# A change to a kernel

A Trainium2 kernel in raw Bass. Each change is traced through the code before it is run; then its result is given, and at the end why.

## The inputs

From the reference program:

~~~python
D_MODEL = 1024
BATCH = 1
SEQ = 256
DEPTH = 2
CHUNK = 64
N_A_LAYERS = DEPTH // 2
N_B_LAYERS = DEPTH - N_A_LAYERS
GMLP_BLOCK = 128
GMLP_WIDTH = D_MODEL
GMLP_GROUPS = 8
GMLP_GROUP_DIM = GMLP_WIDTH // GMLP_GROUPS
N_HEADS = 16
HEAD_DIM = D_MODEL // N_HEADS
LEFT_CHUNKS = 8
BAND = (LEFT_CHUNKS + 1) * CHUNK
PAD = LEFT_CHUNKS * CHUNK
REL_CLIP = 128
REL_SIZE = 2 * REL_CLIP + 1
D_FF = ((8 * D_MODEL // 3 + 127) // 128) * 128
CONV_WIDTH = 3
EPS = 1e-6
NEG_INF = -1e30
HEAD_DIM_2 = 64
N_HEADS_2 = D_MODEL // HEAD_DIM_2
FOX_HEADS = N_HEADS_2 // 2
SWA_HEADS = N_HEADS_2 - FOX_HEADS
SWA_KV_HEADS = max(1, SWA_HEADS // 4)
SWA_WINDOW = 128
Q_BLOCK = 128
DSA_HEADS = N_HEADS_2
DSA_KV_HEADS = max(1, DSA_HEADS // 4)
IDX_HEADS = 8
IDX_DIM = 64
DSA_TOPK_MAX = 256
D_FF_2 = 2816
N_EXPERTS = 8
TOP_K = 2
D_FF_EXPERT = 1408
ROPE_THETA = 10000.0
NORM_EPS = 1e-6
N_EVEN = (DEPTH + 1) // 2
N_ODD = DEPTH // 2
EVEN_IN = sum(EVEN_SPLITS)
ODD_IN = sum(ODD_SPLITS)
def setup_inputs(seed=0):
    out = dict(first_inputs(seed))
    for name, value in second_inputs(seed + 1).items():
        if name != "x":
            out[name + "_2"] = value
    return out
def setup_inputs(seed=0):
    import zlib
    import numpy as np
    out = dict(_drawn_inputs(seed))
    spreads = {}
    factors = {'a_v_norm_g': 3.639,
     'a_b_s': 3.695,
     'kv_norm_g': 4.077,
     'b_norm_g': 8.0,
     'f_conv_b': 3.828,
     'e_norm_mix_2': 3.711,
     'e_sinks_2': 6.449,
     'o_norm_mix_2': 3.004,
     'o_router_b_2': 20.397,
     'o_norm_ffn_2': 3.457}
    for name, (base, spread) in spreads.items():
        noise = np.random.default_rng([zlib.crc32(name.encode()), seed]).standard_normal(out[name].shape)
        drawn = base * np.exp(spread * noise) if base else spread * noise
        out[name] = __import__('jax').numpy.asarray(drawn.astype(out[name].dtype))
    for name, factor in factors.items():
        out[name] = (out[name] * factor).astype(out[name].dtype)
    return out
~~~

## The kernel

This version passes the check below. Parts that the changes do not touch are left out, as marked.

~~~python
from contextlib import ExitStack
import concourse.bass as bass
from concourse import mybir
F32 = mybir.dt.float32
F32R = mybir.dt.float32r
I32 = mybir.dt.int32
U32 = mybir.dt.uint32
ALU = mybir.AluOpType
ACT = mybir.ActivationFunctionType
AXX = mybir.AxisListType.X
P = 128
D = 1024
S = 256
NT = S // P
KT = D // P
DH = 64
NH = D // DH
FF = 2816
FK = FF // P
FE = 1408
NE = 8
W = 512
SLOT = 2048
RAW = 6
SPL = 6
LEAD = 3
AHEAD = 2
MORE = 3
EXP = 18
# ... lines 30 to 56 left out
C_AB = C_BS + KT
# ... lines 58 to 70 left out
        self.width, self.kind, self.q, self.at, self.qat, self.ada = [], [], [], {}, {}, []
        self.nq = 0
        def add(widths, behind=()):
# ... lines 74 to 118 left out
class Tally:
    def __init__(self):
        self.n, self.per, self.i = {}, {}, None
    def up(self, name, k=1):
        self.n[name] = self.n.get(name, 0) + k
        return self(name)
# ... lines 125 to 127 left out
    def loop(self, i, **per):
        self.i, self.per, self.start = i, per, dict(self.n)
# ... lines 130 to 135 left out
def build_program(nc, x_in, cols_in, rows_in, c_in, vg_in, fg1_in, fg_in, pos_in, ws_in, toep_in, rw_in, stream_in, out):
    PL = Plan()
    AT, QAT = PL.at, PL.qat
    ctx = ExitStack()
    with ctx:
        def sb(name, shape, dt=F32):
            return ctx.enter_context(nc.sbuf_tensor(name, shape, dt))
        sems = {}
        def sem(name):
            if name not in sems:
                sems[name] = ctx.enter_context(nc.semaphore(name))
            return sems[name]
        def low(q):
            return wlo[:, PL.s_of[q] % RAW, :]
        with nc.sbuf_tensor("ahi", [P, FK, S], F32R) as ahi, nc.sbuf_tensor("alo", [P, FK, S], F32R) as alo:
            pass
        af = sb("attn_scratch", [P, FK * S])[:, :]
        lf = sb("head_scratch", [P, FK * S])[:, :]
        h = sb("h", [P, NT, D])
        xhi = sb("xhi", [P, KT, S], F32R)
        xlo = sb("xlo", [P, KT, S], F32R)
        with nc.sbuf_tensor("wlo", [P, RAW, SLOT], F32R) as wlo:
            pass
        raw = sb("raw", [P, RAW, SLOT])
        whi = sb("whi", [P, SPL, SLOT], F32R)
        gates = sb("gates", [P, 2, D])
        ident = sb("ident", [P, P])
        ones = sb("ones", [P, P])
# ... lines 164 to 169 left out
        scl2 = sb("scl", [P, 2, 2, KT])
        shf2 = sb("shf", [P, 2, 2, KT])
        gcol = sb("gcol", [P, 2, 2, KT])
        c_row = sb("c_row", [P, D])
        st = sb("st", [P, 64])
        cosT = sb("cosT", [P, NT, DH // 2])
        sinT = sb("sinT", [P, NT, DH // 2])
        posi = sb("posi", [P, NT], I32)
        ps = ctx.enter_context(nc.psum_tensor("ps", [P, 8, 512], F32))
# ... lines 179 to 187 stand in the diff
        g2 = sb("g2", [P, NT, 4])
# ... lines 189 to 194 stand in the diff
        to = tok[:, 0:NT * O_IN].rearrange("p (t d) -> p t d", t=NT)
        xT_c = tok[:, 2 * NT * D:3 * NT * D].rearrange("p (k s) -> p k s", k=KT)
        ab = tok[:, 2048:3072].rearrange("p (t c) -> p t c", t=NT)
        conv = tok[:, 3072:4096].rearrange("p (f s) -> p f s", f=4)
        sg = tok[:, 4096:4608].rearrange("p (f s) -> p f s", f=2)
        bias = af[:, 0:NH * S].rearrange("p (h k) -> p h k", h=NH)
# ... lines 201 to 226 left out
        gt = af[:, 3968:4480].rearrange("p (t k) -> p t k", t=NT)
        eq = af[:, 4480:4992].rearrange("p (t k) -> p t k", t=NT)
        dsab = score
        rws = af[:, 0:KT * NE].rearrange("p (k e) -> p k e", k=KT)
# ... lines 231 to 243 stand in the diff
        def pair(n, w=W):
            return ps[:, 2 * n:2 * n + 2, 0:w]
        def trb(b):
            return ps[:, 6 + b, :].rearrange("p (k s) -> p k s", k=2)
        block = ctx.enter_context(nc.Block())
# ... lines 249 to 265 left out
            eng.wait_ge(sem("lo_done"), PL.s_of[q] + 1 if i is None else i * per + (PL.s_of[q] + 1))
        @block.sync
        def _(sp):
            for t in range(NT):
                sp.dma_start(h[:, t, :], x_in[0, t * P:(t + 1) * P, :]).then_inc(sem(f"x_landed{t}"), 16)
            def load(s, i=None, src=None):
                if s >= RAW:
                    if PL.kind[s - RAW] == "a":
                        sp.wait_ge(sem("lo_done"), s - RAW + 1)
                    else:
                        done = PL.q[s - RAW] + 1
                        sp.wait_ge(sem("w_used"), done if i is None else i * EXP + done)
                w = PL.width[s]
                src = s if src is None else src
                at = stream_in[src, :, 0:w] if i is None else stream_in[bass.ds(i * EXP + src, 1), :, 0:w].rearrange("o p n -> p (o n)")
# ... lines 281 to 294 left out
            sp.wait_ge(sem("counted"), 1)
            most = sp.value_load(count[0:1, NE:NE + 1])
            with sp.If(most > P):
                with sp.Fori(0, NE) as i:
# ... lines 299 to 302 left out
                    with sp.Else():
                        step = 16 * (EXP // RAW)
                        for s in range(AT["more"], AT["more"] + RAW):
                            sp.wait_ge(sem(f"landed{s % RAW}"), i * step + 16 * (s // RAW))
                            sp.sem_inc(sem(f"landed{s % RAW}"), step)
# ... lines 308 to 313 left out
        @block.gpsimd
        def _(g):
            g.memset(ident[:, :], 0.0).then_inc(sem("pool"), 1)
# ... lines 317 to 323 stand in the diff
            g.affine_select(out=tri[:, :], in_=ones[:, :], compare_op=ALU.is_ge, fill=0.0, base=0,
                            pattern=[[1, P]], channel_multiplier=-1).then_inc(sem("consts"), 1)
            g.affine_select(out=causal[:, P:S], in_=causal[:, P:S], compare_op=ALU.is_ge, fill=NEG, base=0,
                            pattern=[[-1, P]], channel_multiplier=1).then_inc(sem("consts"), 1)
            g.affine_select(out=window[:, P:S], in_=window[:, P:S], compare_op=ALU.is_ge, fill=NEG, base=0,
                            pattern=[[-1, P]], channel_multiplier=1).then_inc(sem("consts"), 1)
            g.affine_select(out=window[:, 0:P], in_=window[:, 0:P], compare_op=ALU.is_gt, fill=NEG, base=0,
                            pattern=[[1, P]], channel_multiplier=-1).then_inc(sem("consts"), 1)
            g.dma_start(rw[:, :, :], rw_in.rearrange("(k p) e -> p k e", p=P)).then_inc(sem("rw_landed"), 16)
            g.wait_ge(sem("h_added"), 4)
            g.dma_start(bias, toep_in).then_inc(sem("toep_landed"), 16)
# ... lines 335 to 340 stand in the diff
            T = Tally()
            pos = [0]
            late_x = [False]
            def mm3(o, xh, xl, wh, wl, start, stop):
                pe.matmul(o, xh, wh, start=start, stop=False)
                pe.matmul(o, xh, wl, start=False, stop=False)
                return pe.matmul(o, xl, wh, start=False, stop=stop)
            chunk_n = [0]
            def product(width, kt, xh, xl, at_slot=None, early=False, mid=None, after=None, parts=None):
# ... lines 350 to 355 left out
                for j, n in enumerate(parts):
# ... lines 357 to 363 left out
                    for t in range(NT):
                        for k in range(n):
                            kk = k0 + k
                            last = mm3(ps[:, 2 * pr_ + t, 0:width], xh[:, kk, t * P:(t + 1) * P], xl[:, kk, t * P:(t + 1) * P],
# ... lines 368 to 372 left out
                    last.then_inc(sem("w_used"), 1)
# ... lines 374 to 393 left out
            def tail(src, wait=None):
                pe.wait_ge(sem("tr_free"), T("tr"))
                for t in range(NT):
                    if t and wait:
                        wait()
                    for k in range(4):
                        last = pe.transpose(trb(k // 2)[:, k % 2, t * P:(t + 1) * P], src[:, t, k * P:(k + 1) * P], ident[:, :])
# ... lines 401 to 403 left out
                for r in range(2):
                    pe.wait_ge(sem("tr_free"), T("tr", 1))
                    for t in range(NT):
                        for k in range(2):
                            kk = 4 + 2 * r + k
                            last = pe.transpose(trb(r)[:, k, t * P:(t + 1) * P], src[:, t, kk * P:(kk + 1) * P], ident[:, :])
                    last.then_inc(sem("tr"), 1)
                    T.up("tr")
            def rounds(srcs, first=0):
                for r in range(0, len(srcs), 2):
# ... lines 414 to 416 left out
                    for k in range(r, min(r + 2, len(srcs))):
                        for t in range(NT):
                            src = srcs[k](t)
                            last = pe.transpose(trb(n % 2)[0:src.shape[1], k - r, t * P:(t + 1) * P], src, ident[:, :])
                    last.then_inc(sem("tr"), 1)
                    T.up("tr")
            def normed_product(src, after=None):
# ... lines 424 to 448 left out
                for t in range(NT):
                    for j in range(2):
# ... lines 451 to 456 left out
                        for k in range(4):
# ... lines 458 to 460 left out
                            kk = 4 * j + k
                            last = mm3(ps[:, 2 * pr_ + t, :], xhi[:, kk, t * P:(t + 1) * P], xlo[:, kk, t * P:(t + 1) * P],
                                       wh[:, k, :], wl[:, k, :], kk == 0, kk == KT - 1)
                        if t:
                            last.then_inc(sem("w_used"), 1)
# ... lines 466 to 474 left out
            def transposes(n, i=None):
                pe.wait_ge(sem("tok_ready"), T.up("tok_ready"))
                pe.wait_ge(sem("tr_free"), T("tr"))
                for f in range(n):
                    for t in range(NT):
                        last = pe.transpose(ps[:, 6 + f // 2, (f % 2) * S + t * P:(f % 2) * S + (t + 1) * P],
# ... lines 481 to 736 left out
            def keep_on(n):
                for _ in range(n):
                    pe.matmul(ps[:, 2 * (chunk_n[0] % 2), 0:S], tri[:, :], causal[:, :], start=True, stop=True)
# ... lines 740 to 750 left out
            keep_on(4)
            pe.wait_ge(sem("member"), 1)
# ... lines 753 to 778 stand in the diff
                T.up("x_gt")
            def scatter(gated=False):
                T.up("x_y")
                if not gated:
                    pe.wait_ge(sem("y_copied"), T("x_y"))
                for n in range(2):
                    if gated:
                        pe.wait_ge(sem("yg_split"), T.up("x_ys"))
# ... lines 787 to 790 left out
                    m.then_inc(sem("y_psum"), 1)
            def hidden(j, i):
                w = W if j < 5 else 256
                if j == 3:
                    pe.wait_ge(sem("gt_copied"), T("x_gt"))
                for hf in range(2):
                    s = pos[0]
                    pos[0] += 1
                    if j == 0:
                        pe.wait_ge(sem("xg_ready"), T.up("x_s"))
                    wait_lo(pe, s, i, EXP)
                    wh = whi[:, s % SPL, 0:4 * w].rearrange("p (k n) -> p k n", k=4)
                    wl = low(s)[:, 0:4 * w].rearrange("p (k n) -> p k n", k=4)
                    for k in range(4):
                        kk = 4 * hf + k
                        m = mm3(ps[:, (2, 0, 1)[j % 3], 0:w], xhi[:, kk, 0:P], xlo[:, kk, 0:P], wh[:, k, :], wl[:, k, :],
                                kk == 0, kk == KT - 1)
                    m.then_inc(sem("w_used"), 1)
            def turn(j):
                pe.wait_ge(sem("x_tok"), T.up("x_acc") + 1)
                pe.wait_ge(sem("x_tr_free"), T("x_tr", -1))
                for f in range(2 if j < 5 else 1):
# ... lines 813 to 824 stand in the diff
                    pos[0] += 1
                    pe.wait_ge(sem("x_a"), T.up("x_a"))
                    wait_lo(pe, s, i, EXP)
# ... lines 828 to 834 stand in the diff
                hidden(0, i)
                if not first:
                    scatter()
                hidden(1, i)
                turn(0)
                turn_places()
# ... lines 841 to 857 stand in the diff
            expert(0, last=True)
            for _ in range(6):
                pe.matmul(ps[:, 2, 0:P], tri[:, :], ones[:, :], start=True, stop=True)
            scatter(gated=True)
            pe.wait_ge(sem("counted"), 1)
# ... lines 863 to 874 stand in the diff
                                turn(j - 1)
                            if j == 1:
                                turn_places()
                        out_of(i)
# ... lines 879 to 885 stand in the diff
        def _(act):
            T = Tally()
            act.dma_start(posi[:, :], pos_in).then_inc(sem("rows_landed"), 16)
            act.dma_start(rows[:, :], rows_in.to_broadcast([P, R_END])).then_inc(sem("rows_landed"), 16)
# ... lines 890 to 893 left out
            def split(n, i=None, per=0):
                while pos[0] < min(n, top[0]):
                    q = pos[0]
                    pos[0] += 1
                    s = PL.s_of[q]
                    w = PL.width[s]
                    act.wait_ge(sem(f"landed{s % RAW}"), 16 * (s // RAW + 1) if i is None else i * (16 * (EXP // RAW)) + 16 * (s // RAW + 1))
                    if q >= SPL:
                        act.wait_ge(sem("w_used"), q - SPL + 1 if i is None else i * per + (q - SPL + 1))
                    act.activation(whi[:, q % SPL, 0:w], raw[:, s % RAW, 0:w], ACT.Copy).then_inc(sem("hi_done"), 1)
# ... lines 904 to 939 left out
                act.wait_ge(sem("w_used"), used[0])
# ... lines 941 to 974 left out
            def residual_normed(kt, layer, part, gained=False):
# ... lines 976 to 995 left out
                for t in range(NT):
# ... lines 997 to 1004 left out
                    for k in range(4, KT):
                        m = act.activation(xT_c[:, k, t * P:(t + 1) * P], ps[:, 7, (k - 4) * P:(k - 3) * P], ACT.Identity,
                                           scale=scl2[:, layer, part, k:k + 1], bias=shf2[:, layer, part, k:k + 1])
                    m.then_inc(sem("tr_free"), 1)
            def conv_ffn(layer):
# ... lines 1010 to 1017 left out
                def convolve(j, between=lambda: None):
                    act.wait_ge(sem("tr"), T.up("tr"))
                    act.wait_ge(sem("conv_used"), T("conv_used"))
                    for f in range(4):
                        c = (f % 2) + (f // 2) * FK + 2 * j
                        sc, bi = cols[:, cw + 4 * FK + c:cw + 4 * FK + c + 1], cols[:, cb + c:cb + c + 1]
                        m = act.activation(conv[:, f, :], ps[:, 6 + f // 2, (f % 2) * S:(f % 2 + 1) * S], ACT.Identity,
                                           scale=sc, bias=bi)
# ... lines 1026 to 1234 left out
            for t in range(NT):
# ... lines 1236 to 1238 left out
                act.activation(xT_c[:, 4:KT, t * P:(t + 1) * P], ps[:, 6 + t, :].rearrange("p (k s) -> p k s", k=4), ACT.Copy)\
                    .then_inc(sem("tr_free"), 1)
            act.wait_ge(sem("ms"), T.up("ms"))
            act.activation(st[:, 4:6], st[:, 2:4], ACT.Sqrt).then_inc(sem("rms"), 1)
# ... lines 1243 to 1263 stand in the diff
                split(used[0] + MORE, i, EXP)
                act.wait_ge(sem("w_used"), i * EXP + used[0])
                act.wait_ge(sem("x_tok"), T("x_sg", -1))
                act.activation(sgx[:, 0:m], ps[:, (2, 0, 1)[j % 3], m:2 * m], ACT.Silu).then_inc(sem("x_silu"), 1)
                T.up("x_sg")
            def places():
                act.wait_ge(sem("gt_psum"), T.up("x_gt"))
                act.activation(GT, ps[:, 2, 0:S].rearrange("p (t i) -> p t i", t=NT), ACT.Copy).then_inc(sem("gt_copied"), 1)
# ... lines 1272 to 1278 stand in the diff
                split(used[0] + MORE, i, EXP)
                if not first:
                    act.wait_ge(sem("y_psum"), T.up("x_y", 2))
                if gated:
                    for n in range(2):
                        act.wait_ge(sem("yg"), T.up("x_yg"))
                        act.activation(yhi[:, 4 * n:4 * n + 4, :], yg[:, n * W:(n + 1) * W].rearrange("p (k c) -> p k c", c=P), ACT.Copy)\
                            .then_inc(sem("yg_hi"), 1)
# ... lines 1287 to 1294 stand in the diff
                act.activation(st[:, 30:31], ones[:, 0:1], ACT.Silu)
                for j in range(6):
                    silu(j, i)
                    if j > 0:
                        hi_of(j - 1)
# ... lines 1300 to 1315 stand in the diff
            used[0] += EXP * (NE - 3)
# ... lines 1317 to 1332 stand in the diff
                                hi_of(j - 1)
                            if j == 1:
                                places()
                        split(used[0] + 4, i, EXP)
                        hi_of(5)
# ... lines 1338 to 1344 stand in the diff
            for n in range(2):
                for t in range(NT):
# ... lines 1347 to 1352 left out
            for n in range(2):
                c = slice(n * W, (n + 1) * W)
                act.activation(TA[:, 0, c], macc[:, 0, c], ACT.Copy, scale=st[:, 6:7]).then_inc(sem("out_first"), 1)
        @block.vector
        def _(dve):
# ... lines 1358 to 1360 left out
            def link(ins):
                ins.then_inc(sem("dve"), 1)
                dve.wait_ge(sem("dve"), T.up("dve"))
            top = [QAT["end"]]
            seen = [0]
            def split(n, i=None, per=0):
                while pos[0] < min(n, top[0]):
                    q = pos[0]
                    pos[0] += 1
                    s = PL.s_of[q]
                    w = PL.width[s]
                    dve.wait_ge(sem("hi_done"), q + 1 if i is None else i * per + (q + 1))
                    dve.tensor_tensor(low(q)[:, 0:w], raw[:, s % RAW, 0:w], whi[:, q % SPL, 0:w].bitcast(F32),
                                      ALU.subtract).then_inc(sem("lo_done"), 1)
                    if s + 1 < len(PL.kind) and PL.kind[s + 1] == "a":
                        modulate(s + 1)
            def modulate(s):
                at, layer, n = PL.ada[seen[0]]
# ... lines 1379 to 1383 left out
                for b in range(2):
# ... lines 1385 to 1387 left out
                    at = C_AB + layer * 6 * KT + blk
                    m = dve.tensor_tensor_reduce(wk, wk, c_row[:, :], 1.0, cols[:, at:at + 1], ALU.mult, ALU.add,
                                                 (shf2, scl2, gcol)[kind][:, layer, part, k:k + 1])
                m.then_inc(sem("lo_done"), 1)
                if seen[0] % ADA == 0:
                    dve.wait_ge(sem("lo_done"), s + 1)
                    for part in range(2):
                        at = (C_GEM, C_GEF, C_GOM, C_GOF)[2 * layer + part]
# ... lines 1396 to 1402 left out
                    dve.wait_ge(sem("w_used"), used[0])
# ... lines 1404 to 1424 left out
                        dve.wait_ge(sem("w_used"), used[0] - 1 + r // 2)
# ... lines 1426 to 1461 left out
                        dve.wait_ge(sem("w_used"), used[0])
# ... lines 1463 to 1466 left out
            def residual_normed(kt, gate, layer, part, gained=False):
# ... lines 1468 to 1499 left out
                def halves(t, hf):
# ... lines 1501 to 1542 left out
                dve.wait_ge(sem("w_used"), used[0])
# ... lines 1544 to 1673 left out
            def rope(v, heads, t, rt=rt):
# ... lines 1675 to 1681 left out
                dve.tensor_tensor(r[2], x2, cb, ALU.mult)
                link(dve.tensor_tensor(r[3], x1, sb_, ALU.mult))
# ... lines 1684 to 1690 stand in the diff
                split(r + 1)
            tail(xT_c, (2,))
# ... lines 1693 to 1907 left out
                    dve.wait_ge(sem("w_used"), used[0])
# ... lines 1909 to 1930 left out
            of = lambda c: idxf[:, :, c:c + 1].to_broadcast([P, NT, NE])
            each = experts[:, :].unsqueeze(1).to_broadcast([P, NT, NE])
            cb = comb[:, :, :]
# ... lines 1934 to 1939 stand in the diff
                dve.scalar_tensor_tensor(tlo[:, t, :], h[:, t, :], st[:, 6 + t:7 + t], thi[:, t, :].bitcast(F32), ALU.mult, ALU.subtract)\
                    .then_inc(sem("tokens_split"), 1)
# ... lines 1942 to 1968 stand in the diff
                split(used[0] + MORE, i, EXP)
                dve.wait_ge(sem("x_silu"), T.up("x_silu"))
                dve.tensor_tensor(abx[:, j % 2, 0:m], ps[:, (2, 0, 1)[j % 3], 0:m], sgx[:, 0:m], ALU.mult).then_inc(sem("x_tok"), 1)
# ... lines 1972 to 1979 stand in the diff
                dve.wait_ge(sem("y_hi"), T.up("y_hi"))
                dve.tensor_tensor(ylo, ps[:, 3:5, :].rearrange("p n (k c) -> p (n k) c", c=P), yhi.bitcast(F32), ALU.subtract)\
                    .then_inc(sem("y_copied"), 1)
            def gate_output(i):
                dve.wait_ge(sem("w_used"), i * EXP + used[0])
# ... lines 1985 to 1987 left out
                for n in range(2):
                    dve.wait_ge(sem("yg_hi"), T.up("x_yh"))
                    k = slice(4 * n, 4 * n + 4)
                    dve.tensor_tensor(ylo[:, k, :], yg[:, n * W:(n + 1) * W].rearrange("p (k c) -> p k c", c=P),
                                      yhi[:, k, :].bitcast(F32), ALU.subtract).then_inc(sem("yg_split"), 1)
            def add_expert(i, n):
                dve.wait_ge(sem("y_psum"), T.up("x_y"))
# ... lines 1995 to 1997 left out
                m.then_inc(sem("y_added" if n else "y_left"), 1)
            def add_gated(i, name):
                for n in range(2):
                    dve.wait_ge(sem("y_psum"), T.up("x_y"))
# ... lines 2002 to 2007 left out
                    m.then_inc(sem(name), 1)
            def sum_into_h(t):
# ... lines 2010 to 2016 stand in the diff
            link(dve.tensor_tensor(g2[:, :, 3], g2[:, :, 1], g2[:, :, 2], ALU.mult))
            dve.tensor_tensor(cb, cb, g2[:, :, 2:3].to_broadcast([P, NT, NE]), ALU.mult)
            link(dve.tensor_tensor(eqe[:, :, :], eqe[:, :, :], g2[:, :, 3:4].to_broadcast([P, NT, NE]), ALU.mult))
# ... lines 2020 to 2027 stand in the diff
                one = lambda n: slice(n, n + 1) if first else slice(NE - 2 + n, NE - 1 + n) if last else bass.ds(i + n, 1)
                product(0, i)
# ... lines 2030 to 2033 left out
                for j in range(1, 6):
                    product(j, i)
                    lo_of(j - 1)
                    if j == 4:
                        if not last:
                            dve.wait_ge(sem("gt_copied"), T.up("x_gt"))
# ... lines 2040 to 2051 left out
                if last:
                    sum_into_h(1)
                    gate_output(i)
                else:
# ... lines 2056 to 2062 stand in the diff
            used[0] += EXP * (NE - 3)
            top[0] = QAT["more"]
            expert(0, last=True)
            assert pos[0] == used[0] == QAT["more"]
            most = dve.value_load(count[0:1, NE:NE + 1])
            with dve.If(most > P):
# ... lines 2069 to 2075 stand in the diff
                        find_places(bass.ds(i + NE, 1))
                        split_gathered()
# ... lines 2078 to 2084 left out
                        split(used[0], i, EXP)
                        gate_output(i)
# ... lines 2087 to 2093 stand in the diff
                dve.wait_ge(sem("y_added"), 2 * NE)
                dve.sem_inc(sem("h_end"), 2 * NT)
# ... lines 2096 to 2102 stand in the diff
            dve.wait_ge(sem("h_end"), 2 * NT)
            dve.tensor_tensor(macc[:, 0, :], h[:, 0, :], gates[:, 0, :], ALU.mult).then_inc(sem("end_gain"), 1)
# ... lines 2105 to 2115 left out
def stream_of(a):
    import numpy as np
    pl = Plan()
    out = np.zeros((pl.at["more"], P, SLOT), np.float32)
    place = [0]
# ... lines 2121 to 2132 left out
    def side_by_side(up, gate, width=256):
# ... lines 2134 to 2151 left out
        both = side_by_side(a["o_exp_up_2"][0][e], a["o_exp_gate_2"][0][e]).reshape(KT, P, -1)
# ... lines 2153 to 2190 left out
~~~

## The check

Each version is built for the chip and then run in the instruction-level simulator with its race detector on. The run must end, and the outputs must be finite and agree with the reference within bounds. A version can fail by a data race, a semaphore race, a deadlock, NaN or inf, wrong values, a read of memory that it has not written, or a refusal by the build. The simulator fills memory that was never written with NaN and refuses most reads of bytes that still belong to an earlier tile.

## Change 1, to the kernel above

~~~diff
--- before.py
+++ after.py
@@ -179,9 +179,12 @@
         comb = sb("comb", [P, NT, NE])
         member = sb("member", [P, NT, NE])
         place = sb("place", [P, NT, 2 * NE])
-        count = sb("count", [1, NE + 1], I32)
-        iotai = sb("iotai", [P, P], I32)
-        iota = sb("iota", [P, P])
+        seat = sb("seat", [P, NT, NE])
+        seat8 = sb("seat8", [P, NT, 8])
+        lower = sb("lower", [P, 2, NT, NE])
+        count = sb("count", [1, 2 * NE + 1], I32)
+        iotai = sb("iotai", [P, W], I32)
+        iota = sb("iota", [P, W])
         mx8 = sb("mx8", [P, NT, 8])
         ix8 = sb("ix8", [P, NT, 8], U32)
         idxf = sb("idxf", [P, NT, 8])
@@ -189,6 +192,8 @@
         sx = sb("sx", [P, 2, 4, NT, 4])
         eqe = sb("eqe", [P, NT, NE])
         experts = sb("experts", [P, NE])
+        with nc.sbuf_tensor("token_halves", [P, 2 * NT * D], F32R) as halves:
+            pass
         tok = sb("tok", [P, 3 * NT * D])
         TA, TB, TC = (tok[:, n * NT * D:(n + 1) * NT * D].rearrange("p (t d) -> p t d", t=NT) for n in range(3))
         te = tok[:, 0:NT * E_W].rearrange("p (t d) -> p t d", t=NT)
@@ -231,13 +236,18 @@
         rt_add = st[:, 48:48 + NE]
         macc = TB
         xg = tok[:, 0:KT * P].rearrange("p (k s) -> p k s", k=KT)
-        xt = tok[:, 4608:5632]
-        thi = alo[:, FE // P:FE // P + 8, :].rearrange("p (t k) s -> p t (k s)", t=NT)
-        tlo = ahi[:, FE // P + 1:FE // P + 9, :].rearrange("p (t k) s -> p t (k s)", t=NT)
+        fa = ahi[:, :, :].rearrange("p k s -> p (k s)")
+        fl = alo[:, :, :].rearrange("p k s -> p (k s)")
+        ehi = fa[:, 0:FE].rearrange("p (k s) -> p k s", s=P)
+        elo = fl[:, 0:FE].rearrange("p (k s) -> p k s", s=P)
+        GT = fa[:, 1408:1664].rearrange("p (t i) -> p t i", t=NT)
+        G = fa[:, 1664:1920].rearrange("p (t j) -> p t j", t=NT)
+        everyone = [x.rearrange("p (k c) -> p k c", k=4) for x in (af[:, 1920:4480], lf[:, 1408:3968])]
+        seats = fl[:, 3968:4992].rearrange("p (t c) -> p t c", t=NT)
+        tlo, thi = (halves[:, n * NT * D:(n + 1) * NT * D].rearrange("p (t d) -> p t d", t=NT) for n in range(2))
         sgx = tok[:, 4096:4352]
         abx = tok[:, KT * P:KT * P + W].rearrange("p (b c) -> p b c", b=2)
-        G = ahi[:, FE // P + 9, :].rearrange("p (t j) -> p t j", t=NT)
-        GT = ahi[:, FE // P, :].rearrange("p (t i) -> p t i", t=NT)
+        BLOCK_BANK = (5, 7, 6, 3, 1, 0, 5, 7)
         yhi, ylo = xhi[:, :, P:S], xlo[:, :, P:S]
         yg = tok[:, 4608:5632]
         rt_logit = st[:, 32:48].rearrange("p (t e) -> p t e", t=NT)
@@ -317,7 +327,7 @@
             g.memset(ones[:, :], 1.0).then_inc(sem("pool"), 1)
             g.memset(causal[:, :], 0.0).then_inc(sem("pool"), 1)
             g.memset(window[:, :], 0.0).then_inc(sem("pool"), 1)
-            g.iota(iotai[:, :], [[1, P]], base=1, channel_multiplier=0).then_inc(sem("pool"), 1)
+            g.iota(iotai[:, :], [[1, W]], base=1, channel_multiplier=0).then_inc(sem("pool"), 1)
             g.wait_ge(sem("pool"), 5)
             g.affine_select(out=ident[:, :], in_=ident[:, :], compare_op=ALU.not_equal, fill=1.0, base=0,
                             pattern=[[-1, P]], channel_multiplier=1).then_inc(sem("consts"), 1)
@@ -335,6 +345,9 @@
             g.wait_ge(sem("toep_landed"), 16)
             g.memset(bias[0:DH, :, P + DH:S], NEG).then_inc(sem("bias_ready"), 1)
             g.wait_ge(sem("h_added"), 7 * NT)
+            for b in range(2):
+                m = g.memset(everyone[b][:, :, W:W + P], 0.0)
+            m.then_inc(sem("padded"), 1)
             g.dma_start(gates[:, 0, :], fg_in.to_broadcast([P, D])).then_inc(sem("fg_landed"), 16)
         @block.tensor
         def _(pe):
@@ -753,26 +766,26 @@
             pe.matmul(ps[:, 4, 32:32 + NE], tri[:, :], member[:, 0, :], start=True, stop=True)
             pe.matmul(ps[:, 4, 40:40 + NE], ones[:, :], member[:, 0, :], start=True, stop=False)
             pe.matmul(ps[:, 4, 40:40 + NE], tri[:, :], member[:, 1, :], start=False, stop=True).then_inc(sem("ranks"), 1)
-            pe.matmul(ps[:, 3, 0:NE], ones[:, :], member[:, 0, :], start=True, stop=False)
-            pe.matmul(ps[:, 3, 0:NE], ones[:, :], member[:, 1, :], start=False, stop=True).then_inc(sem("counts"), 1)
+            pe.wait_ge(sem("lower"), 1)
+            for n in range(2 * NT):
+                m = pe.matmul(ps[:, 4, 48:48 + NE], ones[:, :], lower[:, n // 2, n % 2, :], start=n == 0, stop=n == 2 * NT - 1)
+            m.then_inc(sem("offsets"), 1)
+            pe.matmul(ps[:, 4, 56:56 + NE], ones[:, :], member[:, 0, :], start=True, stop=False)
+            pe.matmul(ps[:, 4, 56:56 + NE], ones[:, :], member[:, 1, :], start=False, stop=True).then_inc(sem("counts"), 1)
             pe.wait_ge(sem("tokens_split"), NT)
-            T.n.update(x_acc=0, x_tr=0, x_g=0, x_y=0, x_s=0, x_a=0, x_gt=0, x_ys=0, x_xt=0)
-            def gather():
+            T.n.update(x_acc=0, x_tr=0, x_g=0, x_y=0, x_s=0, x_a=0, x_gt=0, x_ys=0)
+            def gather_everyone():
+                pe.wait_ge(sem("seated"), 1)
+                for k in range(KT):
+                    if k >= 6:
+                        pe.wait_ge(sem(("even_blocks", "odd_blocks")[k % 2]), 1)
+                    c = slice(k * P, (k + 1) * P)
+                    for t in range(NT):
+                        pe.matmul(ps[:, BLOCK_BANK[k], :], thi[:, t, c], seats[:, t, :], start=t == 0, stop=False)
+                        m = pe.matmul(ps[:, BLOCK_BANK[k], :], tlo[:, t, c], seats[:, t, :], start=False, stop=t == NT - 1)
+                    m.then_inc(sem("block"), 1)
+            def turn_places():
                 pe.wait_ge(sem("places"), T.up("x_g"))
-                pe.wait_ge(sem("g_taken"), T("x_g"))
-                for b in range(2):
-                    c = slice(b * W, (b + 1) * W)
-                    for t in range(NT):
-                        pe.matmul(ps[:, 5 + 2 * b, :], G[:, t, :], thi[:, t, c], start=t == 0, stop=False)
-                        m = pe.matmul(ps[:, 5 + 2 * b, :], G[:, t, :], tlo[:, t, c], start=False, stop=t == NT - 1)
-                    m.then_inc(sem("g_psum"), 1)
-            def turn_gathered():
-                for b in range(2):
-                    pe.wait_ge(sem("xt_copied"), T.up("x_xt"))
-                    for k in range(4):
-                        m = pe.transpose(ps[:, 5 + 2 * b, k * P:(k + 1) * P], xt[:, (4 * b + k) * P:(4 * b + k + 1) * P], ident[:, :])
-                    m.then_inc(sem("g_turned"), 1)
-            def turn_places():
                 for t in range(NT):
                     m = pe.transpose(ps[:, 2, t * P:(t + 1) * P], G[:, t, :].bitcast(F32), ident[:, :])
                 m.then_inc(sem("gt_psum"), 1)
@@ -813,12 +826,10 @@
                     m = pe.transpose(ps[:, 6, f * P:(f + 1) * P], abx[:, j % 2, f * P:(f + 1) * P], ident[:, :])
                 m.then_inc(sem("x_tr"), 1)
                 T.up("x_tr")
-            def out_of(i, first=False, turn_next=False):
+            def out_of(i, first=False):
                 if not first:
                     pe.wait_ge(sem("y_added"), T("x_y"))
                 for j in range(6):
-                    if j == 1 and turn_next:
-                        turn_gathered()
                     if j == 2:
                         turn(5)
                     s = pos[0]
@@ -828,7 +839,7 @@
                     for k in range(2 * j, min(2 * j + 2, FE // P)):
                         for n in range(2):
                             a = (k - 2 * j) * D + n * W
-                            m = mm3(ps[:, 3 + n, :], ahi[:, k, 0:P], alo[:, k, 0:P], whi[:, s % SPL, a:a + W],
+                            m = mm3(ps[:, 3 + n, :], ehi[:, k, :], elo[:, k, :], whi[:, s % SPL, a:a + W],
                                     low(s)[:, a:a + W], k == 0, k == FE // P - 1)
                     m.then_inc(sem("w_used"), 1)
             def expert(i, first=False, last=False):
@@ -841,17 +852,11 @@
                 for j in range(2, 6):
                     hidden(j, i)
                     turn(j - 1)
-                if not last:
-                    if not first:
-                        pe.wait_ge(sem("y_left"), T("x_y"))
-                    gather()
-                out_of(i, first, turn_next=not last)
-            gather()
-            turn_gathered()
-            keep_on(6)
+                out_of(i, first)
+            gather_everyone()
             expert(0, first=True)
             with pe.Fori(0, NE - 2) as i:
-                T.loop(i, x_acc=6, x_tr=6, x_g=1, x_xt=2, x_y=1, x_a=6, x_s=2, x_gt=1)
+                T.loop(i, x_acc=6, x_tr=6, x_g=1, x_y=1, x_a=6, x_s=2, x_gt=1)
                 expert(i)
                 T.end(NE - 2)
             pos[0] += EXP * (NE - 3)
@@ -863,12 +868,10 @@
             most = pe.value_load(count[0:1, NE:NE + 1])
             with pe.If(most > P):
                 with pe.Fori(0, NE) as i:
-                    T.loop(i, x_acc=6, x_tr=6, x_g=1, x_xt=2, x_y=1, x_a=6, x_s=2, x_gt=1, x_ys=2)
+                    T.loop(i, x_acc=6, x_tr=6, x_g=1, x_y=1, x_a=6, x_s=2, x_gt=1, x_ys=2)
                     n = pe.value_load(count[0:1, bass.ds(i, 1)])
                     with pe.If(n > P):
                         pe.wait_ge(sem("y_added"), T("x_y"))
-                        gather()
-                        turn_gathered()
                         for j in range(6):
                             hidden(j, i)
                             if j:
@@ -879,7 +882,7 @@
                         scatter(gated=True)
                     with pe.Else():
                         pe.drain()
-                        for name, k in (("g_psum", 2), ("g_turned", 2), ("x_tr", 6), ("gt_psum", 1), ("w_used", EXP), ("y_psum", 2)):
+                        for name, k in (("x_tr", 6), ("gt_psum", 1), ("w_used", EXP), ("y_psum", 2)):
                             pe.sem_inc(sem(name), k)
                     T.end(NE)
         @block.scalar
@@ -1243,21 +1246,21 @@
             act.wait_ge(sem("rt_rinv"), 1)
             for t in range(NT):
                 act.activation(thi[:, t, :], h[:, t, :], ACT.Copy, scale=st[:, 6 + t:7 + t]).then_inc(sem("tokens"), 1)
-            T.n.update(x_tr=0, x_g=0, x_y=0, x_sg=0, x_gt=0, x_yg=0, x_gp=0)
-            def copy_gathered():
-                for b in range(2):
-                    act.wait_ge(sem("g_psum"), T.up("x_gp"))
-                    act.activation(xt[:, b * W:(b + 1) * W], ps[:, 5 + 2 * b, :], ACT.Copy).then_inc(sem("xt_copied"), 1)
-            def take_gathered(between=lambda: None):
+            T.n.update(x_tr=0, x_y=0, x_sg=0, x_gt=0, x_yg=0)
+            def take_everyone():
+                for k in range(0, KT, 2):
+                    act.wait_ge(sem("block"), k + 1)
+                    act.activation(everyone[k // 4][:, k % 4, 0:W], ps[:, BLOCK_BANK[k], :], ACT.Identity, scale=scl2[:, 1, 1, k:k + 1],
+                                   bias=shf2[:, 1, 1, k:k + 1]).then_inc(sem("even_blocks"), 1)
+            def take_gathered(e, past=0, between=lambda: None):
+                at = act.value_load(count[0:1, e], min_val=0, max_val=W - past)
                 for b in range(2):
                     if b:
                         between()
-                    act.wait_ge(sem("g_turned"), T.up("x_g"))
-                    for k in range(4):
-                        kk = 4 * b + k
-                        m = act.activation(xg[:, kk, :], ps[:, 5 + 2 * b, k * P:(k + 1) * P], ACT.Identity,
-                                           scale=scl2[:, 1, 1, kk:kk + 1], bias=shf2[:, 1, 1, kk:kk + 1])
-                    m.then_inc(sem("xg"), 1)
+                    k = slice(4 * b, 4 * b + 4)
+                    x = everyone[b][:, :, bass.ds(at + past, P)]
+                    act.activation(xg[:, k, :], x, ACT.Copy)
+                    act.activation(xhi[:, k, 0:P], x, ACT.Copy).then_inc(sem("xg"), 1)
             def silu(j, i):
                 m = 256 if j < 5 else P
                 used[0] += 2
@@ -1272,7 +1275,7 @@
             def hi_of(j):
                 f = 2 if j < 5 else 1
                 act.wait_ge(sem("x_tr"), T.up("x_tr"))
-                act.activation(ahi[:, 2 * j:2 * j + f, 0:P], ps[:, 6, 0:f * P].rearrange("p (f s) -> p f s", f=f), ACT.Copy)\
+                act.activation(ehi[:, 2 * j:2 * j + f, :], ps[:, 6, 0:f * P].rearrange("p (f s) -> p f s", f=f), ACT.Copy)\
                     .then_inc(sem("x_hi"), 1)
             def output(i, first=False, gated=False):
                 used[0] += 6
@@ -1287,8 +1290,11 @@
                 else:
                     act.wait_ge(sem("w_used"), i * EXP + used[0])
                     act.activation(yhi, ps[:, 3:5, :].rearrange("p n (k c) -> p (n k) c", c=P), ACT.Copy).then_inc(sem("y_hi"), 1)
-            copy_gathered()
-            take_gathered()
+            take_everyone()
+            for b in range(2):
+                act.wait_ge(sem("odd_blocks"), 2 * b + 2)
+                act.wait_ge(sem("even_blocks"), 2 * b + 2)
+                act.activation(xhi[:, 4 * b:4 * b + 4, 0:P], everyone[b][:, :, 0:P], ACT.Copy).then_inc(sem("xg"), 1)
             act.wait_ge(sem("g2"), 1)
             act.activation(g2[:, :, 1], g2[:, :, 0], ACT.Exp).then_inc(sem("g2_act"), 1)
             def expert(i, first=False, last=False):
@@ -1300,16 +1306,19 @@
                     if j == 1:
                         places()
                 if not last:
-                    copy_gathered()
+                    if first:
+                        act.wait_ge(sem("counted"), 1)
+                        act.wait_ge(sem("padded"), 1)
                     split(used[0] + MORE + 1, i, EXP)
-                    take_gathered(lambda: split(used[0] + MORE + 2, i, EXP))
+                    e = NE + 1 + (1 if first else 2)
+                    take_gathered(slice(e, e + 1) if first else bass.ds(i + e, 1), between=lambda: split(used[0] + MORE + 2, i, EXP))
                 else:
                     split(used[0] + MORE + 2, i, EXP)
                 hi_of(5)
                 output(i, first, gated=last)
             expert(0, first=True)
             with act.Fori(0, NE - 2) as i:
-                T.loop(i, x_tr=6, x_g=2, x_gp=2, x_y=2, x_sg=6, x_gt=1)
+                T.loop(i, x_tr=6, x_y=2, x_sg=6, x_gt=1)
                 expert(i)
                 T.end(NE - 2)
             pos[0] += EXP * (NE - 3)
@@ -1317,16 +1326,14 @@
             top[0] = QAT["more"]
             expert(0, last=True)
             assert pos[0] == used[0] == QAT["more"]
-            act.wait_ge(sem("counted"), 1)
             most = act.value_load(count[0:1, NE:NE + 1])
             with act.If(most > P):
                 with act.Fori(0, NE) as i:
-                    T.loop(i, x_tr=6, x_g=2, x_gp=2, x_y=2, x_sg=6, x_gt=1, x_yg=2)
+                    T.loop(i, x_tr=6, x_y=2, x_sg=6, x_gt=1, x_yg=2)
                     n = act.value_load(count[0:1, bass.ds(i, 1)])
                     with act.If(n > P):
                         top[0] = used[0] + EXP
-                        copy_gathered()
-                        take_gathered()
+                        take_gathered(bass.ds(i + (NE + 1), 1), past=P)
                         for j in range(6):
                             silu(j, i)
                             if j > 0:
@@ -1338,7 +1345,7 @@
                         output(i, gated=True)
                     with act.Else():
                         act.drain()
-                        for name, k in (("xt_copied", 2), ("xg", 2), ("hi_done", EXP), ("x_silu", 6), ("gt_copied", 1), ("x_hi", 6), ("yg_hi", 2)):
+                        for name, k in (("xg", 2), ("hi_done", EXP), ("x_silu", 6), ("gt_copied", 1), ("x_hi", 6), ("yg_hi", 2)):
                             act.sem_inc(sem(name), k)
                     T.end(NE)
             act.activation(st[:, 26:27], ones[:, 0:1], ACT.Sqrt)
@@ -1684,7 +1691,7 @@
                 dve.tensor_tensor(x1, r[0], r[1], ALU.subtract)
                 link(dve.tensor_tensor(x2, r[2], r[3], ALU.add))
             dve.sem_inc(sem("conv_used"), 1)
-            for name in ("g_taken", "x_tr_free", "x_tok"):
+            for name in ("x_tr_free", "x_tok"):
                 dve.sem_inc(sem(name), 1)
             for r in range(2):
                 tail(xT_c, (r,))
@@ -1934,6 +1941,9 @@
             dve.tensor_tensor(cb, each, of(0), ALU.is_equal)
             link(dve.tensor_tensor(eqe[:, :, :], each, of(1), ALU.is_equal))
             dve.tensor_tensor(member[:, :, :], cb, eqe[:, :, :], ALU.add).then_inc(sem("member"), 1)
+            for c in range(2):
+                m = dve.tensor_tensor(lower[:, c], each, of(c), ALU.is_gt)
+            m.then_inc(sem("lower"), 1)
             dve.tensor_tensor(g2[:, :, 0], mx8[:, :, 1], mx8[:, :, 0], ALU.subtract).then_inc(sem("g2"), 1)
             for t in range(NT):
                 dve.wait_ge(sem("tokens"), t + 1)
@@ -1942,27 +1952,39 @@
             dve.wait_ge(sem("ranks"), 1)
             pl = place[:, :, 0:NE]
             link(dve.tensor_tensor(pl, ps[:, 4, 32:48].rearrange("p (t e) -> p t e", t=NT), member[:, :, :], ALU.mult))
+            dve.wait_ge(sem("offsets"), 1)
+            link(dve.tensor_tensor(seat[:, :, :], ps[:, 4, 48:48 + NE].unsqueeze(1).to_broadcast([P, NT, NE]), pl, ALU.add))
+            link(dve.tensor_tensor(seat[:, :, :], seat[:, :, :], member[:, :, :], ALU.mult))
             for t in range(NT):
-                m = dve.tensor_scalar(G[:, t, :], iota[:, :], place[:, t, 0:1], None, ALU.is_equal)
-            m.then_inc(sem("places"), 1)
+                m = dve.max(seat8[:, t, :], seat[:, t, :])
+            link(m)
+            for t in range(NT):
+                m = dve.tensor_scalar(seats[:, t, :], iota[:, :], seat8[:, t, 0:1], None, ALU.is_equal)
+            link(m)
+            for t in range(NT):
+                m = dve.scalar_tensor_tensor(seats[:, t, :], iota[:, :], seat8[:, t, 1:2], seats[:, t, :].bitcast(F32),
+                                             ALU.is_equal, ALU.add)
+            m.then_inc(sem("seated"), 1)
             assert used[0] == QAT["moe"] and seen[0] == 2 * ADA
             T.n.update(x_g=0, x_tr=0, x_xg=0, x_y=0, x_silu=0, x_tok=0, x_hi=0, x_a=0, x_added=0, x_gt=0, x_yh=0)
             def find_places(c):
                 for t in range(NT):
-                    m = dve.tensor_scalar(G[:, t, :], iota[:, :], place[:, t, c], None, ALU.is_equal)
+                    m = dve.tensor_scalar(G[:, t, :], iota[:, 0:P], place[:, t, c], None, ALU.is_equal)
                 m.then_inc(sem("places"), 1)
-            def split_gathered(between=lambda: None):
+            def take_everyone():
+                for k in range(1, KT, 2):
+                    dve.wait_ge(sem("block"), k + 1)
+                    dve.tensor_scalar(everyone[k // 4][:, k % 4, 0:W], ps[:, BLOCK_BANK[k], :], scl2[:, 1, 1, k:k + 1],
+                                      shf2[:, 1, 1, k:k + 1], ALU.mult, ALU.add).then_inc(sem("odd_blocks"), 1)
+            def split_gathered(between=lambda: None, first=False):
                 for b in range(2):
                     if b:
                         between()
                     dve.wait_ge(sem("xg"), T.up("x_xg"))
                     k = slice(4 * b, 4 * b + 4)
-                    link(dve.tensor_copy(xhi[:, k, 0:P], xg[:, k, :]))
-                    dve.tensor_tensor(xlo[:, k, 0:P], xg[:, k, :], xhi[:, k, 0:P].bitcast(F32), ALU.subtract)\
-                        .then_inc(sem("xg_ready"), 1)
+                    x = everyone[b][:, :, 0:P] if first else xg[:, k, :]
+                    dve.tensor_tensor(xlo[:, k, 0:P], x, xhi[:, k, 0:P].bitcast(F32), ALU.subtract).then_inc(sem("xg_ready"), 1)
                 T.up("xg_ready", 2)
-                dve.wait_ge(sem("xg_ready"), T("xg_ready"))
-                dve.sem_inc(sem("g_taken"), 1)
             def product(j, i):
                 m = 256 if j < 5 else P
                 used[0] += 2
@@ -1972,8 +1994,8 @@
             def lo_of(j):
                 f = 2 if j < 5 else 1
                 dve.wait_ge(sem("x_hi"), T.up("x_hi"))
-                dve.tensor_tensor(alo[:, 2 * j:2 * j + f, 0:P], ps[:, 6, 0:f * P].rearrange("p (f s) -> p f s", f=f),
-                                  ahi[:, 2 * j:2 * j + f, 0:P].bitcast(F32), ALU.subtract).then_inc(sem("x_a"), 1)
+                dve.tensor_tensor(elo[:, 2 * j:2 * j + f, :], ps[:, 6, 0:f * P].rearrange("p (f s) -> p f s", f=f),
+                                  ehi[:, 2 * j:2 * j + f, :].bitcast(F32), ALU.subtract).then_inc(sem("x_a"), 1)
                 dve.wait_ge(sem("x_a"), T.up("x_a"))
                 dve.sem_inc(sem("x_tr_free"), 1)
             def lo_of_output():
@@ -2010,7 +2032,9 @@
                 link(dve.tensor_tensor(macc[:, t, :], macc[:, t, :], gates[:, 1, :], ALU.mult))
                 link(dve.tensor_tensor(h[:, t, :], macc[:, t, :], h[:, t, :], ALU.add))
             T.n["xg_ready"] = 0
-            split_gathered()
+            take_everyone()
+            split_gathered(first=True)
+            find_places(slice(0, 1))
             dve.wait_ge(sem("g2_act"), 1)
             link(dve.tensor_scalar(g2[:, :, 2], g2[:, :, 1], 1.0, None, ALU.add))
             link(dve.reciprocal(g2[:, :, 2], g2[:, :, 2]))
@@ -2020,8 +2044,9 @@
             dve.tensor_tensor(cb, cb, eqe[:, :, :], ALU.add)
             dve.tensor_scalar(place[:, :, NE:2 * NE], pl, -float(P), None, ALU.add)
             dve.wait_ge(sem("counts"), 1)
-            dve.tensor_reduce(st[0:1, 27:28], ps[0:1, 3, 0:NE], AXX, ALU.max)
-            link(dve.tensor_copy(count[:, 0:NE], ps[0:1, 3, 0:NE]))
+            dve.tensor_reduce(st[0:1, 27:28], ps[0:1, 4, 56:56 + NE], AXX, ALU.max)
+            dve.tensor_copy(count[:, NE + 1:2 * NE + 1], ps[0:1, 4, 48:48 + NE])
+            link(dve.tensor_copy(count[:, 0:NE], ps[0:1, 4, 56:56 + NE]))
             dve.tensor_copy(count[:, NE:NE + 1], st[0:1, 27:28]).then_inc(sem("counted"), 1)
             dve.wait_ge(sem("counted"), 1)
             def expert(i, first=False, last=False):
@@ -2056,7 +2081,7 @@
                     lo_of_output()
             expert(0, first=True)
             with dve.Fori(0, NE - 2) as i:
-                T.loop(i, x_xg=2, x_silu=6, x_hi=6, x_a=6, x_y=2, y_hi=1, dve=2, xg_ready=2, x_tr=0, x_gt=1)
+                T.loop(i, x_xg=2, x_silu=6, x_hi=6, x_a=6, x_y=2, y_hi=1, xg_ready=2, x_tr=0, x_gt=1)
                 expert(i)
                 T.end(NE - 2)
             pos[0] += EXP * (NE - 3)
@@ -2069,7 +2094,7 @@
                 at_last = T("x_y")
                 add_gated(slice(NE - 1, NE), "y_added")
                 with dve.Fori(0, NE) as i:
-                    T.loop(i, x_xg=2, x_silu=6, x_hi=6, x_a=6, x_y=2, x_yh=2, dve=2, xg_ready=2)
+                    T.loop(i, x_xg=2, x_silu=6, x_hi=6, x_a=6, x_y=2, x_yh=2, xg_ready=2)
                     n = dve.value_load(count[0:1, bass.ds(i, 1)])
                     with dve.If(n > P):
                         top[0] = used[0] + EXP
@@ -2087,7 +2112,7 @@
                         add_gated(bass.ds(i, 1), "y_added")
                     with dve.Else():
                         dve.drain()
-                        for name, k in (("places", 1), ("dve", 2), ("xg_ready", 2), ("g_taken", 1), ("lo_done", EXP), ("x_tok", 6),
+                        for name, k in (("places", 1), ("xg_ready", 2), ("lo_done", EXP), ("x_tok", 6),
                                         ("x_a", 6), ("x_tr_free", 6), ("yg", 2), ("yg_split", 2), ("y_added", 1)):
                             dve.sem_inc(sem(name), k)
                     T.end(NE)
@@ -2096,7 +2121,6 @@
             with dve.Else():
                 T.n["x_y"] = at_last
                 add_gated(slice(NE - 1, NE), "h_end")
-                dve.sem_inc(sem("dve"), 2 * NE)
             dve.wait_ge(sem("sq"), T.up("sq", NT))
             dve.tensor_scalar(st[:, 28:30], st[:, 0:2], 1.0 / D, EPS, ALU.mult, ALU.add).then_inc(sem("ms_half"), 1)
             dve.wait_ge(sem("fg_landed"), 16)
~~~

### Trace

1. Hunks in diff order.
- New tiles `seat`, `seat8`, `lower`; `count` grows to 17 columns; `iota`, `iotai` grow to 512 columns.
- `halves` (F32R, 4096 columns) is allocated and released just before `tok`, so it aliases `tok[:, 0:4096]`.
- New views `ehi`, `elo`, `GT`, `G`, `everyone`, `seats`, `thi`, `tlo`; `BLOCK_BANK`.
- GpSimd: wider iota; two memsets of `everyone[b][:, :, 512:640]`, semaphore `padded`.
- PE: offsets group in `ps[:, 4, 48:56]`; counts move from bank 3 to `ps[:, 4, 56:64]`; `gather_everyone` with `seated`, `block`; the `places` wait moves to `turn_places`; `gather`, `turn_gathered` and `keep_on(6)` go.
- ACT: `take_everyone` (`even_blocks`), a new `take_gathered` with a register offset; the `counted` wait moves earlier.
- DVE: `lower`, `seat`, `seats`, `take_everyone` (`odd_blocks`); `g_taken` and two `dve` links per expert go; `count[:, 9:17]` is written.

2. Space and views. Growth is `iota` and `iotai` at 1536 B each plus about 300 B. The total cannot be formed, since several sizes are left out. In `af`: `ehi` 0:1408, `GT` 1408:1664, `G` 1664:1920, `everyone[0]` 1920:4480. In `lf`: `elo` 0:1408, `everyone[1]` 1408:3968, `seats` 3968:4992. All are disjoint and below 5632; 2560/4 = 640 = W + P columns per block.

3. Is the bank 4 accumulation right? The Trainium skill, "PSUM — Partial Sum Buffer", states that a first matmul of a group clears the written-bits of the whole bank, not the data. The groups at 32:40, 40:48, 48:56 and 56:64 run one after another, each closed before the next starts. The sums stay intact.

4. Does DVE read bank 4 while PE writes it? PE runs, in order:
- ranks matmuls, the last with `.then_inc(sem("ranks"), 1)`;
- `pe.wait_ge(sem("lower"), 1)`;
- four matmuls into `ps[:, 4, 48:56]`, then `offsets`;
- two matmuls into `ps[:, 4, 56:64]`, then `counts`.

DVE increments `lower` directly after `member`, well before its `ranks` wait. PE therefore passes the `lower` wait without any tie to DVE's later reads. DVE then executes `dve.wait_ge(sem("ranks"), 1)` and `dve.tensor_tensor(pl, ps[:, 4, 32:48]..., member, ALU.mult)`. The only PE event known to this read is `ranks` = 1. The four offsets matmuls follow that increment and write the same bank on all 128 partitions (`ones[:, :]` gives 128 output partitions). In the other direction, PE waits on nothing that DVE increments after the `pl` read: its next wait, `tokens_split`, stands after these matmuls and is incremented before the read. The same PSUM page states that two engines on one bank and quadrant collide even at disjoint columns, and that guarding goes by bank, not by address. The removed lines put the counts in bank 3, which kept bank 4 quiet after `ranks`. The PE write to columns 48:56 and the DVE read of columns 32:48 are unordered in bank 4.

5. The second read has the same gap. `dve.wait_ge(sem("offsets"), 1)` precedes the read of `ps[:, 4, 48:48 + NE]` into `seat`. The two counts matmuls into `ps[:, 4, 56:56 + NE]` come after the `offsets` increment, and DVE waits on `counts` only much later. This is another unordered pair in bank 4, quadrants 0 to 3. The later reads after `dve.wait_ge(sem("counts"), 1)` are ordered behind all six writes, and `counted` leads through ACT's `x_hi`/`xg` chain before `out_of` writes banks 3 and 4.

6. `lower` reads `idxf` and `experts`, as its neighbours do, and writes a fresh tile; the increment sits on the second write. `lower[:, c]` is 1 where expert e exceeds choice c, so the four-matmul sum is the number of seats below expert e. With rank from 1, seats run from 1 to 512 and match `iota` with `base=1` over 512 columns. `dve.max` over 8 values yields the two nonzero seats first. Each step is separated by `link`. Values hold.

7. `gather_everyone` banks. k = 0..5 use banks 5, 7, 6, 3, 1, 0. k = 6 reuses bank 5 after `even_blocks` ≥ 1, the ACT read of k = 0; k = 7 reuses bank 7 after `odd_blocks` ≥ 1, the DVE read of k = 1. Each reader waits `block` ≥ k + 1, and ACT and DVE read different banks. `hidden(0)` writes bank 2 behind `xg_ready` 1, and `hidden(1)` writes bank 0 after `xg_ready` 2, which follows `odd_blocks` ≥ 4. Those reuses close. The last earlier readers of banks 0, 1, 3 and 5 lie in left-out lines.

8. `halves` against `tok`. `tlo` is `tok[0:2048]`, `thi` is `tok[2048:4096]`. `xg` (0:1024), `abx` (1024:1536) and `macc` (2048:4096) are written after the first expert starts, behind `block` = 8 through `even_blocks` and `odd_blocks`. Whether earlier readers of TA and TB finish before `thi` and `tlo` are written depends on left-out lines.

9. First take on ACT. b = 0 waits `odd_blocks` ≥ 2 and `even_blocks` ≥ 2, covering k = 0..3; b = 1 waits 4 and 4. Expert 0 has offset 0, so columns 0:128 are right. DVE's `split_gathered(first=True)` waits `xg` 1 and 2, which closes its read.

10. `take_gathered`. First trip: e = 10, the offset of expert 1. Loop i = 0: column 11, expert 2; i = 5: column 16, expert 7, the last of 17 columns. `at` ≤ 512 gives reads up to column 640, with the pad ordered by `act.wait_ge(sem("padded"), 1)`. In the overflow loop `at` ≤ 384 plus `past` = 128 ends at 640 too. The write of `xhi[:, k, 0:P]` follows `silu(5)`, which waits `w_used` for `hidden(5)`. `xg` is incremented only on the second activation; the first, writing `xg`, carries none and relies on queue order. The GpSimd memset after `h_added` ≥ 14 overlaps `af` scratch whose last readers are left out.

11. Counts. `places`: one increment from `find_places(slice(0, 1))` plus the per-expert calls, one wait per `turn_places`. The two `link` calls removed from `split_gathered` match the removed `dve=2`, `("dve", 2)` and `2 * NE`. `g_taken`, `g_psum`, `g_turned` and `xt_copied` lose both increments and waits. No wait is left without its increment in the printed lines.

12. Weighing. The missing order in bank 4, steps 4 and 5, is present on every schedule and is met at the start of the routing, before `gather_everyone` and the experts. The open items of steps 7, 8 and 10 are only possible and rest on unseen lines. A refusal by the build for space or for the register-offset operand cannot be shown from the printed lines. The forecast is a data race: DVE's read of `ps[:, 4, 32:48]` against PE's matmuls into `ps[:, 4, 48:56]`, a PSUM bank conflict.

Verdict before the run: it fails with a data race (chance of passing: 10 in 100).

### Result

The version failed with a data race.

~~~text
PsumBankConflict: PSUM bank conflict (core 0): DVE READ(ps) and the earlier PE WRITE(ps) both use PSUM bank 4, partitions 0-31, and nothing orders them: the earlier instruction is PE instruction #4675 and engine DVE is only synchronized with PE instructions through #4669.
Prior Instruction I-6195 :  PE Matmult out=[dt.float32@ps_set+2104:[[4096, 128], [1, 8]]] in=[dt.float32@member_set+8:[[16, 128], [1, 8]], dt.float32@ones_set:[[128, 128], [1, 128]]] start_tensor_calc=False stop_tensor_calc=True tile_size=(128, 128) tile_position=(0, 0)  update:S[counts]++1
Current Instruction I-11663 : DVE TensorTensor wait:S[ranks]>=1 out=[dt.float32@place_set:[[32, 128], [16, 2], [1, 8]]] in=[dt.float32@ps_set+2080:[[4096, 128], [1, 16]], dt.float32@member_set:[[16, 128], [1, 16]]] op=AluOpType.mult  update:S[dve]++1
~~~

## Trying a fix

Steps 4 and 5 found this fault. The DVE TensorTensor waiting S[ranks]>=1 reads `ps[:, 4, 32:48]`, synchronized only through #4669; PE #4675, the matmul updating S[counts], writes `ps[:, 4, 56:64]` unordered. The first read must wait for `counts`, which follows the offsets matmuls too and so covers both reads.

~~~diff
--- before.py
+++ after.py
@@ -1950,5 +1950,5 @@
                 dve.scalar_tensor_tensor(tlo[:, t, :], h[:, t, :], st[:, 6 + t:7 + t], thi[:, t, :].bitcast(F32), ALU.mult, ALU.subtract)\
                     .then_inc(sem("tokens_split"), 1)
-            dve.wait_ge(sem("ranks"), 1)
+            dve.wait_ge(sem("counts"), 1)
             pl = place[:, :, 0:NE]
             link(dve.tensor_tensor(pl, ps[:, 4, 32:48].rearrange("p (t e) -> p t e", t=NT), member[:, :, :], ALU.mult))
~~~

PE writes bank 4 for the last time before `gather_everyone` at the `counts` matmul, so all three DVE reads then follow the writes. No cycle arises: PE needs only `member` and `lower`, both incremented by DVE before this wait. No count or space changes; the `ranks` increment merely goes unwaited. The risk is a second fault hidden behind this one, in scratch reuse under `halves` or `everyone`, or in the register-offset reads. A pass is somewhat more likely than not. Chance of passing: 64 in 100.

The patched version passed the check.

The passing run confirms that waiting on `counts` closes the conflict on bank 4, and the second one that step 5 found; the patched version was not run on a chip. The patch cures the fault. It gives up the overlap of the two early DVE reads with the later matmuls, and leaves the `offsets` wait and the later `counts` wait redundant. "all three DVE reads" miscounts: five DVE instructions read bank 4 there, three of them after the old `counts` wait.

## Why change 1 failed

The rule comes from the Trainium skill, "PSUM — Partial Sum Buffer": two engines on one bank and quadrant collide even at disjoint columns. In the passing kernel the read was safe because the counts went to `ps[:, 3, 0:NE]`, so the `ranks` matmul closed the writes to bank 4.

A chip would be harmed where the accesses overlap: the page reports a collision error and wrong data for the reader.

The trace in hindsight. Step 4 decided it, and its finding holds. It named the offsets matmuls as the partner; the message names the last counts matmul, under the same missing order. One claim of step 5 is false, though the forecast does not rest on it: ACT waits on `counted` only after `hi_of(4)`, while `out_of` begins writing banks 3 and 4 on the first `x_a`, so that route does not come before those writes. The order holds because DVE increments the experts' `x_tok` and `x_a` only after its `count` reads. Step 5's second conflict, the `seat` read against the counts matmuls, was not reached in the failing run; the patched version orders it too. Steps 2, 7, 8 and 10 rested on left-out lines. The build accepted the space and the register-offset operand. The patched version keeps `halves`, the pad memsets and `take_gathered`, so the checker accepts them; that settles nothing about the chip.

To carry over. When small matmul results are packed into spare columns of a PSUM bank that another engine reads, check that every PE write to that bank in the partitions read is ordered before the read or after it, not only the write of the read's own columns.
